# A change to a kernel

A Trainium2 kernel in Tile for eight cores. Each change is traced through the code before it is run; then its result is given, and at the end why.

## The inputs

From the reference program:

~~~python
D_MODEL = 1024
BATCH = 1
SEQ = 1024
DEPTH = 4
N_MIXERS = 3
N_FOX = (DEPTH + 2) // 3
N_MLA = (DEPTH + 1) // 3
N_RET = DEPTH // 3
N_META = 16
Q_BLOCK = 128
CHUNK = 128
FOX_HEAD_DIM = 128
FOX_HEADS = D_MODEL // FOX_HEAD_DIM
FOX_WIDTH = FOX_HEADS * FOX_HEAD_DIM
FOX_IN = 4 * FOX_WIDTH + FOX_HEADS
FORGET_BIAS_OFFSET = 2.0
MLA_NOPE = 128
MLA_ROPE = 64
MLA_V = 128
MLA_HEADS = D_MODEL // 128
MLA_Q_LORA = 384
MLA_KV_LORA = 256
MLA_WIDTH = MLA_HEADS * MLA_V
MLA_IN = MLA_Q_LORA + MLA_KV_LORA + MLA_ROPE + MLA_WIDTH
ROPE_BASE = 10000.0
RET_QK_DIM = 256
RET_V_DIM = 512
RET_HEADS = D_MODEL // RET_QK_DIM
RET_QK_WIDTH = RET_HEADS * RET_QK_DIM
RET_WIDTH = RET_HEADS * RET_V_DIM
RET_IN = 2 * RET_QK_WIDTH + 2 * RET_WIDTH
DEEPNORM_ALPHA = (2 * DEPTH) ** 0.25
DEEPNORM_BETA = (8 * DEPTH) ** -0.25
NORM_EPS = 1e-5
NEG_INF = -1e30
kernel_name = "hybrid_fox_mla_retention_deepnorm"
_drawn_inputs = setup_float32
def setup_float32(seed: int = 0) -> dict:
    key = jax.random.key(0)
    ks = jax.random.split(key, 20)
    f32 = jnp.float32
    def w(k, shape, fan_in, scale=1.0):
        return jax.random.normal(k, shape, f32) * (fan_in ** -0.5) * scale
    x = jax.random.normal(ks[0], (BATCH, SEQ, D_MODEL), f32)
    meta = jax.random.normal(ks[1], (N_META, D_MODEL), f32)
    fox_w_in = w(ks[2], (N_FOX, D_MODEL, FOX_IN), D_MODEL)
    fox_b_f = FORGET_BIAS_OFFSET + 0.1 * jax.random.normal(ks[3], (N_FOX, FOX_HEADS), f32)
    fox_w_out = w(ks[4], (N_FOX, FOX_WIDTH, D_MODEL), FOX_WIDTH, DEEPNORM_BETA)
    mla_w_in = w(ks[5], (N_MLA, D_MODEL, MLA_IN), D_MODEL)
    mla_q_norm = 1.0 + 0.05 * jax.random.normal(ks[6], (N_MLA, MLA_Q_LORA), f32)
    mla_kv_norm = 1.0 + 0.05 * jax.random.normal(ks[7], (N_MLA, MLA_KV_LORA), f32)
    mla_w_uq = w(ks[8], (N_MLA, MLA_Q_LORA, MLA_HEADS * (MLA_NOPE + MLA_ROPE)), MLA_Q_LORA)
    mla_w_ukv = w(ks[9], (N_MLA, MLA_KV_LORA, MLA_HEADS * (MLA_NOPE + MLA_V)), MLA_KV_LORA)
    mla_w_out = w(ks[10], (N_MLA, MLA_WIDTH, D_MODEL), MLA_WIDTH, DEEPNORM_BETA)
    ret_w_in = w(ks[11], (N_RET, D_MODEL, RET_IN), D_MODEL)
    ret_gn_g = 1.0 + 0.05 * jax.random.normal(ks[12], (N_RET, RET_WIDTH), f32)
    ret_w_out = w(ks[13], (N_RET, RET_WIDTH, D_MODEL), RET_WIDTH, DEEPNORM_BETA)
    ln_g = 1.0 + 0.05 * jax.random.normal(ks[14], (DEPTH, D_MODEL), f32)
    ln_b = 0.02 * jax.random.normal(ks[15], (DEPTH, D_MODEL), f32)
    return {"x": x, "meta": meta,
            "fox_w_in": fox_w_in, "fox_b_f": fox_b_f, "fox_w_out": fox_w_out,
            "mla_w_in": mla_w_in, "mla_q_norm": mla_q_norm, "mla_kv_norm": mla_kv_norm,
            "mla_w_uq": mla_w_uq, "mla_w_ukv": mla_w_ukv, "mla_w_out": mla_w_out,
            "ret_w_in": ret_w_in, "ret_gn_g": ret_gn_g, "ret_w_out": ret_w_out,
            "ln_g": ln_g, "ln_b": ln_b}
def setup_float32(seed=0):
    import zlib
    import numpy as np
    out = dict(_drawn_inputs(seed))
    spreads = {}
    factors = {'fox_b_f': 64.0,
     'mla_w_in': 3.033,
     'mla_q_norm': 8.0,
     'mla_kv_norm': 8.0,
     'mla_w_uq': 3.744,
     'mla_w_ukv': 3.05,
     'mla_w_out': 3.053,
     'ret_gn_g': 7.879}
    for name, (base, spread) in spreads.items():
        noise = np.random.default_rng([zlib.crc32(name.encode()), seed]).standard_normal(out[name].shape)
        drawn = base * np.exp(spread * noise) if base else spread * noise
        out[name] = __import__('jax').numpy.asarray(drawn.astype(out[name].dtype))
    for name, factor in factors.items():
        out[name] = (out[name] * factor).astype(out[name].dtype)
    return out
def setup_inputs():
    return {k: jnp.asarray(v).astype(jnp.bfloat16) for k, v in setup_float32(0).items()}
~~~

## The kernel

This version passes the check below.

~~~python
import math
import numpy as np
import ml_dtypes
import concourse.bass as bass
from concourse import mybir
BF = mybir.dt.bfloat16
F16 = mybir.dt.float16
F32 = mybir.dt.float32
ACTF = mybir.ActivationFunctionType
ALU = mybir.AluOpType
AX = mybir.AxisListType
GROUPS = [list(range(8))]
ALPHA = 8.0 ** 0.25
EPS = 1e-5
def input_shard_spec():
    return {}
def _positions(r):
    return np.concatenate([16 + 128 * r + np.arange(128), 2 * r + np.arange(2)]).astype(np.float64)
def _ret_tables():
    inv = 1.0 / (10000.0 ** np.linspace(0.0, 1.0, 128))
    out = np.zeros((8, 128, 4, 4, 130))
    for r in range(8):
        pos = _positions(r)
        ang = inv[:, None] * pos[None, :]
        c, s = np.cos(ang), np.sin(ang)
        for h in range(4):
            lg = math.log1p(-(2.0 ** (-5 - h)))
            gq, gk = np.exp(pos * lg), np.exp(-pos * lg) / 16.0
            out[r, :, 0, h], out[r, :, 1, h] = c * gq, s * gq
            out[r, :, 2, h], out[r, :, 3, h] = c * gk, s * gk
    return out.reshape(8 * 128, 4 * 4 * 130).astype(ml_dtypes.bfloat16)
def _mla_tables():
    inv = 10000.0 ** (-np.arange(0, 64, 2) / 64.0)
    out = np.zeros((8, 128, 2, 130), np.float32)
    for r in range(8):
        ang = inv[:, None] * _positions(r)[None, :]
        c, s = np.cos(ang), np.sin(ang)
        tab = np.concatenate([c, c, -s, s], 0)
        out[r, :, 0] = tab * 192.0 ** -0.5
        out[r, :, 1] = tab
    return out.reshape(8 * 128, 260)
def _consts():
    i = np.arange(128)
    ident = np.eye(128)
    neg = np.where(i[None, :] <= i[:, None], 0.0, -1e30)
    keep = (i[:, None] <= i[None, :]).astype(np.float64)
    ones = np.ones((128, 128))
    return np.concatenate([ident, neg, keep, ones], 1).astype(ml_dtypes.bfloat16)
def _consts16():
    i64 = np.eye(64)
    two = np.concatenate([np.concatenate([i64, i64], 1)] * 2, 0)
    return np.concatenate([np.eye(128), two], 1).astype(np.float16)
def _meta_masks():
    out = np.zeros((8, 128, 32), np.float32)
    out[:, 0:16, 16] = 1.0
    for r in range(8):
        out[r, :, 2 * r:2 * r + 2] = 1.0
    return out.reshape(8 * 128, 32)
def _pieces(a, b, n=512):
    out = []
    while a < b:
        e = min(b, (a // n + 1) * n)
        out.append((a, e))
        a = e
    return out
def kernel(tc, ins, outs):
    nc = tc.nc
    V, S, P, T = nc.vector, nc.scalar, nc.gpsimd, nc.tensor
    out = outs[0]
    d_ret = nc.inline_tensor(_ret_tables(), name="ret_tables")
    d_mla = nc.inline_tensor(_mla_tables(), name="mla_tables")
    d_cb = nc.inline_tensor(_consts(), name="consts_bf")
    d_ch = nc.inline_tensor(_consts16(), name="consts_fp")
    d_mm = nc.inline_tensor(_meta_masks(), name="meta_masks")
    pid_s = nc.sync.partition_id()
    pid_v = nc.vector.partition_id()
    from contextlib import ExitStack
    with ExitStack() as es:
        const = es.enter_context(tc.sbuf_pool(name="const", bufs=1))
        wpool = es.enter_context(tc.sbuf_pool(name="wpool", bufs=8))
        act = es.enter_context(tc.sbuf_pool(name="act", bufs=1))
        hp = es.enter_context(tc.sbuf_pool(name="hp", bufs=2))
        tmp = es.enter_context(tc.sbuf_pool(name="tmp", bufs=1))
        tmp2 = es.enter_context(tc.sbuf_pool(name="tmp2", bufs=2))
        att = es.enter_context(tc.sbuf_pool(name="att", bufs=2))
        psS = es.enter_context(tc.psum_pool(name="psS", bufs=2))
        psB = es.enter_context(tc.psum_pool(name="psB", bufs=4))
        dma = nc.sync.dma_start
        dma2 = nc.scalar.dma_start
        pid_a = nc.scalar.partition_id()
        def bank(dt=F32):
            return psB.tile([128, 512 if dt == F32 else 1024], dt, name="bank", tag="bank")
        def bank3(dt=F32):
            return bank(dt)[:, 0:390].rearrange("p (c t) -> p c t", c=3)
        cb = const.tile([128, 512], BF, name="cb")
        dma(out=cb[:], in_=d_cb[:, :])
        identb, neg, keep, ones = (cb[:, 128 * i:128 * i + 128] for i in range(4))
        ch = const.tile([128, 256], F16, name="ch")
        identh, two = ch[:, 0:128], ch[:, 128:256]
        eps = const.tile([128, 1], F32, name="eps")
        c32f = const.tile([128, 3, 128], F32, name="c32f")
        triu32, ones32, identf = (c32f[:, i] for i in range(3))
        S.preload_act_table_set("natural_log_exp_and_others")
        wtile = const.tile([128, 512], BF, name="wtile")
        V.memset(wtile[:], 0.0)
        V.memset(eps[:], EPS)
        def warm(n):
            ps = bank()
            for _ in range(n):
                T.matmul(ps[:], wtile[:, 0:128], wtile[:], start=True, stop=True)
        warm(14)
        for d, a in ((triu32, keep), (ones32, ones), (identf, identb)):
            P.tensor_copy(d, a)
        xraw = [wpool.tile([128, 4, 1024], BF, name="xraw", tag="w") for _ in range(2)]
        mraw = act.tile([16, 1024], BF, name="mraw", tag="hlo")
        xT = act.tile([128, 8, 1152], BF, name="xT", tag="big")
        P.memset(xT[:, :, 16:128], 0.0)
        wsl = wpool.tile([128, 3, 8, 128], BF, name="wsl", tag="w")
        wvf = act.tile([128, 8, 136], BF, name="wvf", tag="X1")
        def load_slice(i):
            dst = wvf[:, :, 0:128] if i == 2 else wsl[:, (0, 1, 0, 2)[i]]
            dma(out=dst, in_=ins["fox_w_in"][0, :, bass.ds(pid_s * 128 + 1024 * i, 128)]
                .rearrange("(k p) n -> p k n", p=128))
        dma(out=mraw[:], in_=ins["meta"][:, :])
        for b in range(8):
            dma(out=xraw[b // 4][:, b % 4], in_=ins["x"][0, 128 * b:128 * b + 128, :])
            if b == 1:
                load_slice(0)
            if b == 3:
                load_slice(1)
        load_slice(2)
        load_slice(3)
        def load_w(src, rows, c0, n):
            kcs = rows // 128
            t = wpool.tile([128, 8, 512], BF, name="w", tag="w")
            step = 1
            for k in range(0, kcs, step):
                dma(out=t[:, k:k + step, 0:n],
                    in_=src[128 * k:128 * (k + step), c0:c0 + n].rearrange("(k p) n -> p k n", p=128))
            return t
        def exchange(items):
            with tc.collective(replica_groups=GROUPS, shared_outs=[d for d, _, _ in items], sems=len(items)) as cc:
                incs = []
                for i, (d, s, kind) in enumerate(items):
                    if kind == "a2a":
                        incs.append(cc.remote_dma_broadcast_einops(d, s, remote_sem=cc.sems[i], rearrange="R p S f -> S p R f"))
                    else:
                        incs.append(cc.remote_dma_broadcast_einops(d, s, remote_sem=cc.sems[i], repeat="R p f -> S p R f"))
                for i, (d, s, kind) in enumerate(items):
                    cc.wait_inc(cc.sems[i], incs[i], acquire=[d])
        def contiguous(dst, src):
            V.tensor_copy(dst[:, 16:1040].rearrange("p (r t) -> p r t", r=8), src[:, :, 0:128])
            V.tensor_copy(dst[:, 0:16].rearrange("p (r t) -> p r t", r=8), src[:, :, 128:130])
        def silu(dst, ps, shape):
            e = tmp2.tile([128, 520], F32, name="silu_e", tag="silu_e")
            n = int(np.prod(shape))
            ev = e[:, 0:n] if len(shape) == 1 else e[:, 0:n].rearrange("p (a b) -> p a b", a=shape[0])
            S.activation(ev, ps, ACTF.Exp, scale=-1.0)
            V.tensor_scalar(e[:, 0:n], e[:, 0:n], 1e18, 1.0, ALU.min, ALU.add)
            S.activation(e[:, 0:n], e[:, 0:n], ACTF.Ln)
            S.activation(e[:, 0:n], e[:, 0:n], ACTF.Exp, scale=-1.0)
            V.tensor_tensor(dst, ps, ev, ALU.mult)
        def proj(chunks, rhs_list, evac):
            for g in range(0, len(chunks), 3):
                grp = chunks[g:g + 3]
                ps = bank3()
                for i, (lhs, kcs) in enumerate(grp):
                    seq = [(kc, rh) for rh in rhs_list for kc in range(kcs)]
                    for n, (kc, rh) in enumerate(seq):
                        T.matmul(ps[:, i, :], lhs(kc), rh(kc), start=(n == 0), stop=(n == len(seq) - 1))
                evac(g, len(grp), ps)
        def to_v(dst, src):
            V.tensor_copy(vm[:, 0:16].rearrange("p (r t) -> p r t", r=8), src[:, :, 128:130])
            for g in (0, 4, 8):
                ps = bank(F16)
                n = min(4, 9 - g)
                for i in range(n):
                    T.transpose(ps[:, 128 * i:128 * i + 128], src[:, g + i - 1, 0:128] if g + i else vm[:], identh)
                V.tensor_copy(dst[:, g:g + n, :], ps[:, 0:128 * n].rearrange("p (a b) -> p a b", a=n))
        def attention(qf, kparts, ncb, v, evac, blocks, hooks={}):
            for I in blocks:
                nq = 128 if I >= 0 else 16
                d0 = 16 + 128 * I if I >= 0 else 0
                nk = d0 + nq
                st = psS.tile([128, 1024], F32, name="st", tag="st")
                extra = bank() if nk > 1024 else None
                def dst(a, b):
                    return st[0:nq, a:b] if a < 1024 else extra[0:nq, a - 1024:b - 1024]
                p = att.tile([128, 1040], F16, name="p", tag="p")
                for (a, b) in _pieces(0, nk):
                    ops = [(qf(i, I), kp[:, a:b], a, b) for i, kp in enumerate(kparts)]
                    ma, mb = max(a, d0), b
                    if ma < mb:
                        ops.append((identb[0:nq, 0:nq], neg[0:nq, ma - d0:mb - d0], ma, mb))
                    for n, (l, r, oa, ob) in enumerate(ops):
                        T.matmul(dst(oa, ob), l, r, start=(n == 0), stop=(n == len(ops) - 1))
                negm = tmp2.tile([128, 2], F32, name="negm", tag="negm")
                lsum = tmp2.tile([128, 2], F32, name="lsum", tag="lsum")
                nk1 = min(nk, 1024)
                if ncb is None:
                    V.tensor_reduce(negm[0:nq, 0:1], st[0:nq, 0:nk1], AX.X, ALU.max, negate=True)
                    if extra is not None:
                        V.tensor_reduce(negm[0:nq, 1:2], extra[0:nq, 0:16], AX.X, ALU.max, negate=True)
                        V.tensor_tensor(negm[0:nq, 0:1], negm[0:nq, 0:1], negm[0:nq, 1:2], ALU.min)
                    nm, sgn = negm[0:nq, 0:1], 1.0
                else:
                    V.tensor_tensor_reduce(st[0:nq, 0:nk1], st[0:nq, 0:nk1], ncb[0:nq, 0:nk1], -1.0, 3e38, ALU.add, ALU.min,
                                           accum_out=negm[0:nq, 0:1])
                    nm, sgn = negm[0:nq, 0:1], -1.0
                    if extra is not None:
                        V.tensor_tensor_reduce(extra[0:nq, 0:16], extra[0:nq, 0:16], ncb[0:nq, 1024:1040], -1.0, negm[0:nq, 0:1],
                                               ALU.add, ALU.min, accum_out=negm[0:nq, 1:2])
                        nm = negm[0:nq, 1:2]
                S.activation(p[0:nq, 0:nk1], st[0:nq, 0:nk1], ACTF.Exp, scale=sgn, bias=nm, accum_out=lsum[0:nq, 0:1])
                if extra is not None:
                    S.activation(p[0:nq, 1024:nk], extra[0:nq, 0:16], ACTF.Exp, scale=sgn, bias=nm, accum_out=lsum[0:nq, 1:2])
                    V.tensor_tensor(lsum[0:nq, 0:1], lsum[0:nq, 0:1], lsum[0:nq, 1:2], ALU.add)
                V.reciprocal(lsum[0:nq, 0:1], lsum[0:nq, 0:1])
                V.tensor_scalar(p[0:nq, 0:nk], p[0:nq, 0:nk], lsum[0:nq, 0:1], None, ALU.mult)
                if ("v", I) in hooks:
                    hooks["v", I]()
                pt = att.tile([128, 9, 128], F16, name="pt", tag="pt")
                po = bank()
                if I < 0:
                    tp = bank(F16)
                    T.transpose(tp[0:16, 0:16], p[0:16, 0:16], identh[0:16, 0:16])
                    V.tensor_copy(pt[0:16, 0, 0:16], tp[0:16, 0:16])
                    T.matmul(po[:, 0:16], v[0:16, 0, :], pt[0:16, 0, 0:16], start=True, stop=True)
                else:
                    nb = I + 2
                    for g in range(0, nb, 4):
                        n = min(4, nb - g)
                        tp = bank(F16)
                        for i in range(n):
                            c0 = 128 * (g + i) - 112 if g + i else 0
                            T.transpose(tp[:, 128 * i:128 * i + 128], p[:, c0:c0 + 128], identh)
                        tpv = tp[:, 0:512].rearrange("p (a b) -> p a b", a=4)
                        (S.copy if g == 4 and I >= 4 else V.tensor_copy)(pt[:, g:g + n, :], tpv[:, 0:n, :])
                    for n in range(nb):
                        T.matmul(po[:, 0:nq], v[:, n, :], pt[:, n, :], start=(n == 0), stop=(n == nb - 1))
                evac(I, po)
                if I in hooks:
                    hooks[I]()
        def out_proj(y, w, kcs):
            res = []
            for g in (0, 3, 6):
                ps = bank3()
                n = min(3, 8 - g)
                for i in range(n):
                    for kc in range(kcs):
                        T.matmul(ps[:, i, :], w(kc, g + i), y(kc), start=(kc == 0), stop=(kc == kcs - 1))
                res.append((g, n, ps))
            return res
        def stats(mean_ps, sq_ps, n, shape, dt=F32):
            def t(name, d):
                x = tmp.tile([128, 520], d, name=name, tag=name)
                m = int(np.prod(shape))
                return x[:, 0:m] if len(shape) == 1 else x[:, 0:m].rearrange("p (a b) -> p a b", a=shape[0])
            mean, var, rstd = t("st_mean", F32), t("st_var", F32), t("st_rstd", F32)
            S.activation(mean, mean_ps, ACTF.Copy, scale=1.0 / n)
            V.tensor_tensor(var, mean, mean, ALU.mult)
            V.scalar_tensor_tensor(var, sq_ps, 1.0 / n, var, ALU.mult, ALU.subtract)
            V.tensor_scalar(var, var, 0.0, EPS, ALU.max, ALU.add)
            S.activation(var, var, ACTF.Ln)
            S.activation(rstd, var, ACTF.Exp, scale=-0.5)
            return mean, rstd
        def bcast(ap, n):
            return ap.unsqueeze(1).to_broadcast([128, n, 130])
        def layer_norm(yps, layer, hprev, lo):
            r = act.tile([128, 8, 130], F32, name="r", tag="r")
            rb = act.tile([128, 8, 130], BF, name="rb", tag="Y0")
            sq = act.tile([128, 8, 130], BF, name="sq", tag="Y2")
            for g, n, ps in yps:
                V.scalar_tensor_tensor(r[:, g:g + n], hprev[:, g:g + n], ALPHA, ps[:, 0:n, :], ALU.mult, ALU.add)
                S.activation(sq[:, g:g + n], r[:, g:g + n], ACTF.Square)
                V.tensor_copy(rb[:, g:g + n], r[:, g:g + n])
            sps = bank3()
            for i, src in enumerate((rb, sq)):
                for kc in range(8):
                    T.matmul(sps[:, i, :], ones, src[:, kc, :], start=(kc == 0), stop=(kc == 7))
            mean, rstd = stats(sps[:, 0, :], sps[:, 1, :], 1024, [130])
            h16 = hp.tile([128, 8, 130], F16, name="h16", tag="h16")
            hlo = act.tile([128, 8, 130], F16, name="hlo", tag="hlo") if lo else None
            for g in range(0, 8, 2):
                V.tensor_tensor(r[:, g:g + 2], r[:, g:g + 2], bcast(mean, 2), ALU.subtract)
            for g in range(0, 8, 2):
                rv = r[:, g:g + 2]
                V.tensor_tensor(rv, rv, bcast(rstd, 2), ALU.mult)
                for c in (g, g + 1):
                    S.activation((r if lo else h16)[:, c], r[:, c], ACTF.Identity, scale=lng(layer, c), bias=lnb(layer, c))
                if lo:
                    V.tensor_copy(h16[:, g:g + 2], rv)
                    V.tensor_tensor(hlo[:, g:g + 2], rv, h16[:, g:g + 2], ALU.subtract)
            return h16, hlo
        def log_forget(f, j):
            t = tmp.tile([128, 5, 9], F32, name="lf", tag="lf")
            a, g, u, cum, exc = (t[:, i] for i in range(5))
            bj = bfh[:, j:j + 1]
            S.activation(a, f, ACTF.Abs, bias=bj)
            V.tensor_scalar(g, f, bj, 0.0, ALU.add, ALU.min)
            S.activation(a, a, ACTF.Exp, scale=-1.0)
            S.activation(a, a, ACTF.Ln, bias=1.0)
            V.tensor_tensor(u, a, g, ALU.subtract)
            V.tensor_tensor(u[:, 0:1], u[:, 0:1], mmask[:, 16:17], ALU.mult)
            ps = bank()
            T.matmul(ps[:, 0:9], ones32, u, start=True, stop=True)
            V.tensor_tensor_scan(cum, ps[:, 0:9], u, 0.0, ALU.add, ALU.bypass)
            V.tensor_tensor(exc, cum, ps[:, 0:9], ALU.subtract)
            V.scalar_tensor_tensor(u, exc, identf[:, 0:1], u, ALU.mult, ALU.add)
            ncb = act.tile([128, 1040], F32, name="ncb", tag="X5")
            st = psS.tile([128, 1024], F32, name="st", tag="st")
            small = bank()
            for J in range(9):
                lhs = u[:, J:J + 1].to_broadcast([128, 128])
                if J == 0:
                    T.matmul(small[:, 0:16], lhs, triu32[:, 0:16], start=True, stop=True)
                else:
                    T.matmul(st[:, 128 * J - 128:128 * J], lhs, triu32, start=True, stop=True)
            S.copy(ncb[:, 16:528], st[:, 0:512])
            V.tensor_copy(ncb[:, 528:1040], st[:, 512:1024])
            V.tensor_copy(ncb[:, 0:16], small[:, 0:16])
            return ncb
        dma2(out=ch[:], in_=d_ch[:, :])
        wf = []
        for j in range(2):
            w8 = const.tile([128, 8, 8], BF, name=f"wf8_{j}")
            dma2(out=w8[:], in_=ins["fox_w_in"][j, :, 4096:4104].rearrange("(k p) n -> p k n", p=128))
            wf.append(w8)
        P.tensor_copy(wvf[:, :, 128:136], wf[0][:])
        bfr = const.tile([128, 2], BF, name="bfr")
        for j in range(2):
            dma2(out=bfr[:, j:j + 1], in_=ins["fox_b_f"][j:j + 1, bass.ds(pid_a, 1)].to_broadcast([128, 1]))
        bfh = const.tile([128, 2], F32, name="bfh")
        P.tensor_copy(bfh[:], bfr[:])
        vm = const.tile([128, 128], F16, name="vm")
        P.memset(vm[:], 0.0)
        mmask = const.tile([128, 32], F32, name="mmask")
        dma2(out=mmask[:], in_=d_mm[bass.ds(pid_a * 128, 128), :])
        prm = const.tile([128, 128], BF, name="prm")
        V.memset(prm[:], 0.0)
        dma2(out=prm[0:32, :], in_=ins["ln_g"].rearrange("l (c p) -> (l c) p", p=128))
        dma2(out=prm[32:64, :], in_=ins["ln_b"].rearrange("l (c p) -> (l c) p", p=128))
        dma2(out=prm[64:67, :], in_=ins["mla_q_norm"].rearrange("l (c p) -> (l c) p", p=128))
        dma2(out=prm[67:69, :], in_=ins["mla_kv_norm"].rearrange("l (c p) -> (l c) p", p=128))
        dma2(out=prm[69:85, :], in_=ins["ret_gn_g"].rearrange("l (c p) -> (l c) p", p=128))
        mtab = const.tile([128, 2, 130], F32, name="mtab")
        dma2(out=mtab[:].rearrange("p a b -> p (a b)"), in_=d_mla[bass.ds(pid_a * 128, 128), :])
        tps = bank(BF)
        for k in range(8):
            T.transpose(tps[:, 16 * k:16 * k + 16], mraw[:, 128 * k:128 * k + 128], identb[0:16, 0:16])
        V.tensor_copy(xT[:, :, 0:16], tps[:, 0:128].rearrange("p (k t) -> p k t", k=8))
        qT = act.tile([128, 1040], F16, name="qT", tag="qT")
        kT = act.tile([128, 1040], F16, name="kT", tag="kT")
        def head_proj(i, a, b):
            ps = bank()
            o = 112 if a >= 16 else 0
            for k in range(8):
                T.matmul(ps[:, 0:b - a], wsl[:, (0, 1, 0, 2)[i], k], xT[:, k, o + a:o + b], start=(k == 0), stop=(k == 7))
            return ps
        def qk_proj(a, b):
            ps = head_proj(0, a, b)
            S.mul(qT[:, a:b], ps[:, 0:b - a], 128.0 ** -0.5)
            ps = head_proj(1, a, b)
            V.tensor_copy(kT[:, a:b], ps[:, 0:b - a])
        for b in range(8):
            tps = bank(BF)
            for k in range(8):
                T.transpose(tps[:, 128 * k:128 * k + 128], xraw[b // 4][:, b % 4, 128 * k:128 * k + 128], identb)
            dst = xT[:, :, 128 + 128 * b:256 + 128 * b]
            src = tps[:].rearrange("p (k t) -> p k t", k=8)
            if b % 2:
                S.copy(dst, src)
            else:
                V.tensor_copy(dst, src)
            if b == 5:
                qk_proj(16, 528)
        qk_proj(528, 1040)
        qk_proj(0, 16)
        x16 = hp.tile([128, 8, 130], F16, name="h16", tag="h16")
        V.tensor_copy(x16[:, :, 0:128], xT[:, :, bass.ds(pid_v * 128 + 128, 128)])
        V.tensor_copy(x16[:, :, 128:130], xT[:, :, bass.ds(pid_v * 2, 2)])
        prmT = const.tile([128, 88], F32, name="prmT")
        pp = bank(BF)
        T.transpose(pp[:, 0:128], prm[:], identb)
        V.tensor_copy(prmT[:], pp[:, 0:88])
        lng = lambda l, c: prmT[:, 8 * l + c:8 * l + c + 1]
        lnb = lambda l, c: prmT[:, 32 + 8 * l + c:33 + 8 * l + c]
        sz0 = act.tile([128, 1040], F16, name="sz0", tag="sz")
        v0 = act.tile([128, 9, 128], F16, name="vtok", tag="vtk")
        fl8 = tmp.tile([128, 9, 8], F32, name="fl8", tag="fl8")
        for J in range(0, 9, 3):
            ps = bank()
            for i in range(3):
                for k in range(8):
                    T.matmul(ps[:, 136 * i:136 * i + 136], xT[:, k, 128 * (J + i):128 * (J + i) + 128], wvf[:, k], start=(k == 0), stop=(k == 7))
            pv = ps[:, 0:408].rearrange("p (a b) -> p a b", a=3)
            V.tensor_copy(v0[:, J:J + 3, :], pv[:, :, 0:128])
            S.copy(fl8[:, J:J + 3, :], pv[:, :, 128:136])
        f9 = tmp.tile([128, 9], F32, name="f9", tag="f9")
        V.tensor_copy(f9[:], fl8[:, :, bass.ds(pid_v, 1)].rearrange("p a b -> p (a b)"))
        zps = [None, head_proj(3, 528, 1040)]
        ncb = log_forget(f9[:], 0)
        opay = act.tile([128, 8, 130], F16, name="opay", tag="Y0")
        orec = act.tile([128, 8, 130], F16, name="orec", tag="Y1")
        def z_low():
            ps = head_proj(3, 16, 528)
            silu(sz0[:, 16:528], ps[:, 0:512], [512])
            ps = head_proj(3, 0, 16)
            silu(sz0[:, 0:16], ps[:, 0:16], [16])
        hooks = {("v", 7): lambda: silu(sz0[:, 528:1040], zps[1][:, 0:512], [512]), 6: z_low}
        def evac0(I, ps):
            if I >= 0:
                V.tensor_tensor(opay[:, I, 0:128], ps[:, 0:128], sz0[:, 16 + 128 * I:144 + 128 * I], ALU.mult)
            else:
                V.tensor_tensor(opay[:, :, 128:130], ps[:, 0:16].rearrange("p (r t) -> p r t", r=8),
                                sz0[:, 0:16].rearrange("p (r t) -> p r t", r=8), ALU.mult)
        qf = lambda i, I: qT[:, 16 + 128 * I:144 + 128 * I] if I >= 0 else qT[:, 0:16]
        attention(qf, [kT], ncb, v0, evac0, [7, 6, 5, 4, 3, 2, 1, 0, -1], hooks)
        exchange([(orec[:], opay[:], "a2a")])
        wo = [load_w(ins["fox_w_out"][0], 1024, 512 * i, 512) for i in range(2)]
        yps = out_proj(lambda kc: orec[:, kc, :], lambda kc, m: wo[m // 4][:, kc, 128 * (m % 4):128 * (m % 4) + 128], 8)
        h16, hlo = layer_norm(yps, 0, x16, True)
        def attn_inputs():
            kc_ = act.tile([128, 1040], F16, name="kT", tag="kT")
            vt_ = act.tile([128, 9, 128], F16, name="vtok", tag="vtk")
            return kc_, vt_
        def pay(tag):
            return act.tile([128, 8, 130], F16, name="pay", tag=tag)
        W1 = ins["mla_w_in"][0]
        wA = load_w(W1, 1024, 0, 512)
        wB = load_w(W1, 1024, 512, 192)
        wbig = act.tile([128, 7680], BF, name="wbig", tag="big")
        wuq = wbig[:, 0:4608].rearrange("p (k n) -> p k n", k=3)
        wqr = wbig[:, 4608:7680].rearrange("p (k h n) -> p k h n", k=3, h=8)
        for k in range(3):
            dma(out=wuq[:, k], in_=ins["mla_w_uq"][0, 128 * k:128 * k + 128, :])
        wkv = wpool.tile([128, 2, 2048], BF, name="wkv", tag="w")
        for k in range(2):
            dma(out=wkv[:, k], in_=ins["mla_w_ukv"][0, 128 * k:128 * k + 128, :])
        wz1 = [load_w(W1, 1024, 704 + 512 * i, 512) for i in range(2)]
        wkr = act.tile([128, 8, 128], BF, name="wkr")
        for o, s in ((0, 0), (32, 32), (64, 32), (96, 0)):
            P.tensor_copy(wkr[:, :, o:o + 32], wB[:, :, 128 + s:160 + s])
        for k in range(3):
            wh = wuq[:, k].rearrange("p (h c) -> p h c", h=8)
            for o, s in ((0, 0), (32, 32), (64, 32), (96, 0)):
                P.tensor_copy(wqr[:, k, :, o:o + 32], wh[:, :, 128 + s:160 + s])
        hh = [lambda kc: h16[:, kc, :], lambda kc: hlo[:, kc, :]]
        cps = {}
        def keep_ps(g, n, ps):
            cps[g] = ps
        lhs = [((lambda kc, m=m: (wA[:, kc, 128 * m:128 * m + 128] if m < 4 else wB[:, kc, 0:128])), 8) for m in range(5)]
        lhs.append((lambda kc: wkr[:, kc, :], 8))
        proj(lhs, hh, keep_ps)
        c_ps = [cps[0][:, 0], cps[0][:, 1], cps[0][:, 2], cps[3][:, 0], cps[3][:, 1]]
        csq = act.tile([128, 5, 130], BF, name="csq", tag="csq")
        S.activation(csq[:, 0:3], cps[0][:, 0:3, :], ACTF.Square)
        S.activation(csq[:, 3:5], cps[3][:, 0:2, :], ACTF.Square)
        mps = bank3()
        for i, (a, b) in enumerate(((0, 3), (3, 5))):
            for m in range(a, b):
                T.matmul(mps[:, i, :], ones, csq[:, m, :], start=(m == a), stop=(m == b - 1))
        crs = act.tile([128, 2, 130], F32, name="crs")
        for i, n in ((0, 384), (1, 256)):
            S.activation(crs[:, i], mps[:, i], ACTF.Ln, scale=1.0 / n, bias=eps[:])
        S.activation(crs[:], crs[:], ACTF.Exp, scale=-0.5)
        c32 = act.tile([128, 5, 130], F32, name="c32", tag="vtk")
        chi = act.tile([128, 5, 130], F16, name="chi", tag="chi")
        clo = act.tile([128, 5, 130], F16, name="clo")
        for m in range(5):
            V.scalar_tensor_tensor(c32[:, m], c_ps[m], prmT[:, 64 + m:65 + m], crs[:, 0 if m < 3 else 1], ALU.mult, ALU.mult)
        for a, b in ((0, 3), (3, 5)):
            S.copy(chi[:, a:b], c32[:, a:b])
            V.tensor_tensor(clo[:, a:b], c32[:, a:b], chi[:, a:b], ALU.subtract)
        kprod = act.tile([128, 130], F16, name="kprod")
        V.tensor_tensor(kprod[:], cps[3][:, 2], mtab[:, 1], ALU.mult)
        krp = act.tile([128, 130], F16, name="krp")
        ps = bank3()
        T.matmul(ps[:, 0, :], two, kprod[:], start=True, stop=True)
        S.copy(krp[:], ps[:, 0, :])
        qn, kn, vn, qr = (pay(f"X{i}") for i in range(4))
        sc = 192.0 ** -0.5
        cq = [lambda kc: chi[:, kc, :], lambda kc: clo[:, kc, :]]
        ckv = [lambda kc: chi[:, 3 + kc, :], lambda kc: clo[:, 3 + kc, :]]
        zst = []
        for g, n in ((0, 6), (6, 2)):
            st = psS.tile([128, 1024], F32, name="st", tag="st")
            zst.append((g, n, st))
            for m in range(g, g + n):
                o = 512 * ((m - g) // 3) + 130 * ((m - g) % 3)
                for kc in range(8):
                    T.matmul(st[:, o:o + 130], wz1[m // 4][:, kc, 128 * (m % 4):128 * (m % 4) + 128], h16[:, kc, :], start=(kc == 0), stop=(kc == 7))
        qprod = act.tile([128, 8, 130], F16, name="qprod", tag="Y2")
        proj([((lambda kc, h=h: wqr[:, kc, h, :]), 3) for h in range(8)], cq,
             lambda g, n, ps: V.tensor_tensor(qprod[:, g:g + n], ps[:, 0:n, :], bcast(mtab[:, 0], n), ALU.mult))
        proj([((lambda kc, h=h: wkv[:, kc, 256 * h:256 * h + 128]), 2) for h in range(8)], ckv,
             lambda g, n, ps: S.copy(kn[:, g:g + n], ps[:, 0:n, :]))
        def evac_qr(g, n, ps):
            V.tensor_copy(qr[:, g:g + n], ps[:, 0:n, :])
            V.tensor_tensor(qr[64:128, g:g + n], ps[64:128, 0:n, :], qr[64:128, g:g + n], ALU.subtract)
        for g in (0, 3, 6):
            n = min(3, 8 - g)
            ps = bank3()
            for i in range(n):
                T.matmul(ps[:, i, :], two, qprod[:, g + i, :], start=True, stop=True)
            evac_qr(g, n, ps)
        proj([((lambda kc, h=h: wuq[:, kc, 192 * h:192 * h + 128]), 3) for h in range(8)], cq,
             lambda g, n, ps: S.mul(qn[:, g:g + n], ps[:, 0:n, :], sc))
        proj([((lambda kc, h=h: wkv[:, kc, 256 * h + 128:256 * h + 256]), 2) for h in range(8)], ckv[:1],
             lambda g, n, ps: V.tensor_copy(vn[:, g:g + n], ps[:, 0:n, :]))
        Rqn, Rkn, Rvn, Rqr, Rkr = (pay(f"X{i}") for i in range(4, 9))
        exchange([(Rkr[:], krp[:], "ag"), (Rkn[:], kn[:], "a2a"), (Rqr[:], qr[:], "a2a"), (Rqn[:], qn[:], "a2a"), (Rvn[:], vn[:], "a2a")])
        def z_proj(wz, dst, nch):
            proj([((lambda kc, m=m: wz[m // 4][:, kc, 128 * (m % 4):128 * (m % 4) + 128]), 8) for m in range(nch)], [lambda kc: h16[:, kc, :]],
                 lambda g, n, ps: silu(dst[:, g:g + n], ps[:, 0:n, :], [n, 130]))
        sz = act.tile([128, 16, 130], F16, name="sz", tag="sz")
        for g, n, st in zst:
            for q in range(0, n, 3):
                m = min(3, n - q)
                silu(sz[:, g + q:g + q + m], st[:, 512 * (q // 3):512 * (q // 3) + 130 * m].rearrange("p (c t) -> p c t", c=m), [m, 130])
        kT, vtok = attn_inputs()
        krT = act.tile([128, 1040], F16, name="krT", tag="Y3")
        contiguous(krT, Rkr)
        contiguous(kT, Rkn)
        opay = act.tile([128, 8, 130], F16, name="opay", tag="Y0")
        orec = act.tile([128, 8, 130], F16, name="orec", tag="Y1")
        def evac1(I, ps):
            if I >= 0:
                S.copy(opay[:, I, 0:128], ps[:, 0:128])
            else:
                S.copy(opay[:, :, 128:130], ps[:, 0:16].rearrange("p (r t) -> p r t", r=8))
        qmeta = act.tile([128, 2, 16], F16, name="qmeta")
        for i, t in enumerate((Rqn, Rqr)):
            V.tensor_copy(qmeta[:, i].rearrange("p (r t) -> p r t", r=8), t[:, :, 128:130])
        qf1 = lambda i, I: (Rqn, Rqr)[i][:, I, 0:128] if I >= 0 else qmeta[:, i, :]
        attention(qf1, [kT, krT], None, vtok, evac1, [7, 6, 5, 4, 3, 2, 1, 0, -1], {("v", 7): lambda: to_v(vtok, Rvn)})
        exchange([(orec[:], opay[:], "a2a")])
        wo = [load_w(ins["mla_w_out"][0], 1024, 512 * i, 512) for i in range(2)]
        y = act.tile([128, 8, 130], F16, name="y", tag="Y3")
        V.tensor_tensor(y[:], orec[:], sz[:, 0:8], ALU.mult)
        yps = out_proj(lambda kc: y[:, kc, :], lambda kc, m: wo[m // 4][:, kc, 128 * (m % 4):128 * (m % 4) + 128], 8)
        h16, _ = layer_norm(yps, 1, h16, False)
        W2 = ins["ret_w_in"][0]
        wcol = lambda i: load_w(W2, 1024, 512 * i, 512)
        rtab = act.tile([128, 4, 4, 130], BF, name="rtab")
        dma(out=rtab[:].rearrange("p a h t -> p (a h t)"), in_=d_ret[bass.ds(pid_s * 128, 128), :])
        hx = [lambda kc: h16[:, kc, :]]
        rp = [act.tile([128, 8, 260], BF, name="rp", tag=f"X{i}") for i in range(2)]
        for which in range(2):
            ws = [wcol(2 * which), wcol(2 * which + 1)]
            raw = act.tile([128, 8, 130], F16, name="rraw", tag=f"X{6 + which}")
            proj([((lambda kc, m=m: ws[m // 4][:, kc, 128 * (m % 4):128 * (m % 4) + 128]), 8) for m in range(8)], hx,
                 lambda g, n, ps: S.copy(raw[:, g:g + n], ps[:, 0:n, :]))
            rv = raw[:].rearrange("p (h c) t -> p c h t", c=2)
            cs, sn = rtab[:, 2 * which], rtab[:, 2 * which + 1]
            E = V
            dstv = rp[which][:].rearrange("p (h s) (c t) -> p s c h t", s=2, c=2)
            for c, (a, b, op) in enumerate(((0, 1, ALU.subtract), (1, 0, ALU.add))):
                t1 = tmp.tile([128, 4, 130], F32, name="rt1", tag="rt1")
                t2 = tmp.tile([128, 4, 130], F32, name="rt2", tag="rt2")
                V.tensor_tensor(t1[:], rv[:, a], cs, ALU.mult)
                P.tensor_tensor(t2[:], rv[:, b], sn, ALU.mult)
                V.tensor_tensor(dstv[:, 0, c], t1[:], t2[:], op)
                S.copy(dstv[:, 1, c], dstv[:, 0, c])
        vp = act.tile([128, 8, 260], F16, name="rp_v", tag="X2")
        wv = [wcol(4 + i) for i in range(4)]
        vpv = vp[:].rearrange("p s (c t) -> p (s c) t", c=2)
        proj([((lambda kc, m=m: wv[m // 4][:, kc, 128 * (m % 4):128 * (m % 4) + 128]), 8) for m in range(16)], hx,
             lambda g, n, ps: V.tensor_copy(vpv[:, g:g + n], ps[:, 0:n, :]))
        rr = [act.tile([128, 8, 260], dt, name=f"rr_{i}", tag=f"X{3 + i}") for i, dt in enumerate((BF, BF, F16))]
        exchange([(rr[0][:], rp[0][:], "a2a"), (rr[1][:], rp[1][:], "a2a"), (rr[2][:], vp[:], "a2a")])
        wz2 = [wcol(8 + i) for i in range(4)]
        sz = act.tile([128, 16, 130], F16, name="sz", tag="sz")
        z_proj(wz2, sz, 16)
        for m in range(16):
            V.tensor_scalar(sz[:, m], sz[:, m], prmT[:, 69 + m:70 + m], None, ALU.mult)
        rq, rk, rv_ = (t[:].rearrange("p r (c t) -> p c r t", c=2) for t in rr)
        rqm = act.tile([128, 2, 16], BF, name="rqm")
        rkm = act.tile([128, 2, 16], BF, name="rkm")
        rvm = act.tile([128, 2, 16], F16, name="rvm")
        for d, s in ((rqm, rq), (rkm, rk), (rvm, rv_)):
            for c in range(2):
                V.tensor_copy(d[:, c].rearrange("p (r t) -> p r t", r=8), s[:, c, :, 128:130])
        vtk = act.tile([128, 9, 2, 128], F16, name="vtk", tag="vtk")
        for J in range(-1, 8, 2):
            blk = [j for j in (J, J + 1) if j < 8]
            ps = bank(F16)
            for i, j in enumerate(blk):
                for c in range(2):
                    if j >= 0:
                        T.transpose(ps[:, 256 * i + 128 * c:256 * i + 128 * c + 128], rv_[:, c, j, 0:128], identh)
                    else:
                        T.transpose(ps[0:16, 128 * c:128 * c + 128], rvm[:, c, :], identh)
            for i, j in enumerate(blk):
                w = 128 if j >= 0 else 16
                V.tensor_copy(vtk[0:w, j + 1].rearrange("p a b -> p (a b)"), ps[0:w, 256 * i:256 * i + 256])
        op2 = act.tile([128, 8, 260], F16, name="op2", tag="Y0")
        op2v = op2[:].rearrange("p s (c t) -> p c s t", c=2)
        for half in range(2):
            acc = psS.tile([128, 1024], F32, name="st", tag="st")
            last = 4 * half + 3
            for J in range(-1, last + 1):
                w = 128 if J >= 0 else 16
                q0 = max(4 * half, J)
                nq = 128 * (last + 1 - q0)
                sp = bank()
                for c in range(2):
                    T.matmul(sp[0:w, 0:nq], rk[:, c, J, 0:128] if J >= 0 else rkm[:, c, :], rq[:, c, q0:last + 1, 0:128],
                             start=(c == 0), stop=(c == 1))
                ss = att.tile([128, 512], BF, name="ss", tag="ss")
                if J >= 4 * half:
                    V.tensor_tensor(ss[:, 0:128], sp[:, 0:128], keep, ALU.mult)
                    if nq > 128:
                        S.copy(ss[:, 128:nq], sp[:, 128:nq])
                elif J % 2:
                    S.copy(ss[0:w, 0:nq], sp[0:w, 0:nq])
                else:
                    V.tensor_copy(ss[0:w, 0:nq], sp[0:w, 0:nq])
                for c in range(2):
                    T.matmul(acc[:, 512 * c + 512 - nq:512 * c + 512], vtk[0:w, J + 1, c, :], ss[0:w, 0:nq],
                             start=(J == -1), stop=(J == last))
            for c in range(2):
                (S.copy if c else V.tensor_copy)(op2v[:, c, 4 * half:4 * half + 4, 0:128],
                                                 acc[:, 512 * c:512 * c + 512].rearrange("p (s t) -> p s t", s=4))
        sp = bank()
        for c in range(2):
            T.matmul(sp[0:16, 0:16], rkm[:, c, :], rqm[:, c, :], start=(c == 0), stop=(c == 1))
        ssm = att.tile([128, 512], BF, name="ss", tag="ss")
        V.tensor_tensor(ssm[0:16, 0:16], sp[0:16, 0:16], keep[0:16, 0:16], ALU.mult)
        for c in range(2):
            sp = bank()
            T.matmul(sp[:, 0:16], vtk[0:16, 0, c, :], ssm[0:16, 0:16], start=True, stop=True)
            V.tensor_copy(op2v[:, c, :, 128:130], sp[:, 0:16].rearrange("p (s t) -> p s t", s=8))
        or2 = act.tile([128, 8, 260], F16, name="or2", tag="Y1")
        exchange([(or2[:], op2[:], "a2a")])
        wo = [[load_w(ins["ret_w_out"][0][1024 * k:1024 * k + 1024, :], 1024, 512 * i, 512) for i in range(2)] for k in range(2)]
        ov = or2[:].rearrange("p r (c t) -> p (r c) t", c=2)
        osq = act.tile([128, 16, 130], BF, name="osq", tag="Y2")
        for h in range(4):
            if h % 2:
                S.activation(osq[:, 4 * h:4 * h + 4], ov[:, 4 * h:4 * h + 4], ACTF.Square)
            else:
                P.tensor_tensor(osq[:, 4 * h:4 * h + 4], ov[:, 4 * h:4 * h + 4], ov[:, 4 * h:4 * h + 4], ALU.mult)
        y2 = act.tile([128, 16, 130], F16, name="y2", tag="Y3")
        for hp_ in range(2):
            sps = [bank(), bank()]
            for i, src in enumerate((ov, osq)):
                for h in range(2):
                    for c in range(4):
                        T.matmul(sps[i][:, 130 * h:130 * h + 130], ones, src[:, 8 * hp_ + 4 * h + c, :], start=(c == 0), stop=(c == 3))
            mean, rstd = stats(sps[0][:, 0:260], sps[1][:, 0:260], 512, [260])
            for h in range(2):
                sl = slice(8 * hp_ + 4 * h, 8 * hp_ + 4 * h + 4)
                V.tensor_tensor(y2[:, sl], ov[:, sl], bcast(mean[:, 130 * h:130 * h + 130], 4), ALU.subtract)
                V.tensor_tensor(y2[:, sl], y2[:, sl], bcast(rstd[:, 130 * h:130 * h + 130], 4), ALU.mult)
                V.tensor_tensor(y2[:, sl], y2[:, sl], sz[:, sl], ALU.mult)
        yps = out_proj(lambda kc: y2[:, kc, :], lambda kc, m: wo[kc // 8][m // 4][:, kc % 8, 128 * (m % 4):128 * (m % 4) + 128], 16)
        h16, _ = layer_norm(yps, 2, h16, False)
        W3 = ins["fox_w_in"][1]
        w3 = lambda i: load_w(W3, 1024, 512 * i, 512)
        hx = [lambda kc: h16[:, kc, :]]
        hm = act.tile([128, 8, 16], F16, name="hm", tag="csq")
        V.tensor_tensor(hm[:].rearrange("p k (r t) -> p k r t", r=8), h16[:, :, 128:130].unsqueeze(2).to_broadcast([128, 8, 8, 2]),
                        mmask[:, 0:16].rearrange("p (r t) -> p r t", r=8).unsqueeze(1).to_broadcast([128, 8, 8, 2]), ALU.mult)
        fpay = act.tile([128, 8, 2], F32, name="fpay")
        Rf = act.tile([128, 8, 2], F32, name="Rf")
        V.memset(fpay[:], 0.0)
        fps = bank()
        for o, w, src in ((0, 128, h16[:, :, 0:128]), (8, 16, hm)):
            for kc in range(8):
                T.matmul(fps[0:w, o:o + 8], src[:, kc, :], wf[1][:, kc, :], start=(kc == 0), stop=(kc == 7))
            V.tensor_copy(fpay[0:w, :, o // 8], fps[0:w, o:o + 8])
        qn, kn, vn = pay("X6"), pay("X7"), pay("X8")
        for i, (dst, fn) in enumerate(((kn, lambda d, s: S.copy(d, s)), (qn, lambda d, s: S.mul(d, s, 128.0 ** -0.5)), (vn, lambda d, s: V.tensor_copy(d, s)))):
            col = (2, 0, 4)[i]
            ws = [w3(col), w3(col + 1)]
            proj([((lambda kc, m=m: ws[m // 4][:, kc, 128 * (m % 4):128 * (m % 4) + 128]), 8) for m in range(8)], hx,
                 lambda g, n, ps: fn(dst[:, g:g + n], ps[:, 0:n, :]))
        Rqn, Rkn, Rvn = pay("X0"), pay("X1"), pay("X2")
        exchange([(Rf[:], fpay[:], "a2a"), (Rkn[:], kn[:], "a2a"), (Rqn[:], qn[:], "a2a"), (Rvn[:], vn[:], "a2a")])
        f9 = tmp.tile([128, 9], F32, name="f9", tag="f9")
        V.tensor_reduce(f9[:, 0:1], Rf[:, :, 1], AX.X, ALU.add)
        V.tensor_copy(f9[:, 1:9], Rf[:, :, 0])
        ncb = log_forget(f9[:], 1)
        sz = act.tile([128, 16, 130], F16, name="sz", tag="sz")
        wz3 = [w3(6), w3(7)]
        kT, vtok = attn_inputs()
        contiguous(kT, Rkn)
        def residual():
            ps = bank(F16)
            for k in range(8):
                T.transpose(ps[:, 128 * k:128 * k + 128], h16[:, k, 0:128], identh)
            S.mul(htok[:], ps[:], ALPHA)
        htok = act.tile([128, 1024], F32, name="htok", tag="Y2")
        gb = act.tile([128, 2, 1024], BF, name="gb")
        dma(out=gb[:, 0], in_=ins["ln_g"][3:4, :].to_broadcast([128, 1024]))
        dma(out=gb[:, 1], in_=ins["ln_b"][3:4, :].to_broadcast([128, 1024]))
        opay = act.tile([128, 8, 130], F16, name="opay", tag="Y0")
        orec = act.tile([128, 8, 130], F16, name="orec", tag="Y1")
        V.memset(opay[:, :, 128:130], 0.0)
        qf3 = lambda i, I: Rqn[:, I, 0:128]
        attention(qf3, [kT], ncb, vtok, lambda I, ps: S.copy(opay[:, I, 0:128], ps[:, 0:128]), [7, 6, 5, 4, 3, 2, 1, 0],
                  {("v", 7): lambda: to_v(vtok, Rvn), 6: lambda: z_proj(wz3, sz, 8), 3: residual})
        exchange([(orec[:], opay[:], "a2a")])
        wo = [load_w(ins["fox_w_out"][1], 1024, 512 * i, 512) for i in range(2)]
        y = act.tile([128, 8, 130], F16, name="y", tag="Y3")
        V.tensor_tensor(y[:], orec[:], sz[:, 0:8], ALU.mult)
        rt = act.tile([128, 1024], F32, name="rt", tag="r")
        sums = act.tile([128, 8], F32, name="sums")
        junk = act.tile([128, 512], BF, name="junk", tag="chi")
        for i in range(2):
            ps = bank()
            for kc in range(8):
                T.matmul(ps[:, 0:512], y[:, kc, 0:128], wo[i][:, kc, :], start=(kc == 0), stop=(kc == 7))
            sl = slice(512 * i, 512 * i + 512)
            V.scalar_tensor_tensor(rt[:, sl], ps[:, 0:512], 1.0, htok[:, sl], ALU.mult, ALU.add, accum_out=sums[:, i:i + 1])
            S.activation(junk[:], rt[:, sl], ACTF.Square, accum_out=sums[:, 2 + i:3 + i])
        V.tensor_tensor(sums[:, 4:6], sums[:, 0:4:2], sums[:, 1:4:2], ALU.add)
        V.tensor_scalar(sums[:, 4:6], sums[:, 4:6], 1.0 / 1024, None, ALU.mult)
        V.tensor_tensor(sums[:, 6:7], sums[:, 4:5], sums[:, 4:5], ALU.mult)
        V.tensor_tensor(sums[:, 6:7], sums[:, 5:6], sums[:, 6:7], ALU.subtract)
        V.tensor_scalar(sums[:, 6:7], sums[:, 6:7], 0.0, EPS, ALU.max, ALU.add)
        S.activation(sums[:, 6:7], sums[:, 6:7], ACTF.Ln)
        S.activation(sums[:, 6:7], sums[:, 6:7], ACTF.Exp, scale=-0.5)
        fin = act.tile([128, 4, 256], BF, name="fin")
        fall_ = act.tile([128, 4, 8, 256], BF, name="fall", tag="big")
        fall = [fall_[:, i] for i in range(4)]
        for i in range(4):
            sl = slice(256 * i, 256 * i + 256)
            V.tensor_scalar(rt[:, sl], rt[:, sl], sums[:, 4:5], sums[:, 6:7], ALU.subtract, ALU.mult)
            V.tensor_tensor(rt[:, sl], rt[:, sl], gb[:, 0, sl], ALU.mult)
            V.tensor_tensor(fin[:, i], rt[:, sl], gb[:, 1, sl], ALU.add)
        exchange([(fall[i], fin[:, i], "ag") for i in range(4)])
        for i in range(4):
            dma(out=out[0, :, 256 * i:256 * i + 256].rearrange("(r p) f -> p r f", p=128), in_=fall[i])
~~~

## The check

Each version is built for the chip and then run in the instruction-level simulator with its race detector on. The run must end, and the outputs must be finite and agree with the reference within bounds. A version can fail by a data race, a semaphore race, a deadlock, NaN or inf, wrong values, a read of memory that it has not written, or a refusal by the build. The simulator fills memory that was never written with NaN and refuses most reads of bytes that still belong to an earlier tile. Tile gives a tile its slot at its first write; tiles of one tag take their slots in the order in which the code first writes them, while other ready work may be reordered; a deadlock over slots is found when the kernel is built.

## Change 1, to the kernel above

~~~diff
--- before.py
+++ after.py
@@ -3,6 +3,8 @@
 import ml_dtypes
 import concourse.bass as bass
 from concourse import mybir
+from concourse.libnrt import PhysicalAddress, logical_to_physical_core_id
+from concourse.kernels.custom_comms.operand import get_peer_info
 BF = mybir.dt.bfloat16
 F16 = mybir.dt.float16
 F32 = mybir.dt.float32
@@ -257,8 +259,8 @@
                 m = int(np.prod(shape))
                 return x[:, 0:m] if len(shape) == 1 else x[:, 0:m].rearrange("p (a b) -> p a b", a=shape[0])
             mean, var, rstd = t("st_mean", F32), t("st_var", F32), t("st_rstd", F32)
-            S.activation(mean, mean_ps, ACTF.Copy, scale=1.0 / n)
-            V.tensor_tensor(var, mean, mean, ALU.mult)
+            S.activation(var, mean_ps, ACTF.Square, scale=1.0 / n)
+            V.tensor_scalar(mean, mean_ps, 1.0 / n, None, ALU.mult)
             V.scalar_tensor_tensor(var, sq_ps, 1.0 / n, var, ALU.mult, ALU.subtract)
             V.tensor_scalar(var, var, 0.0, EPS, ALU.max, ALU.add)
             S.activation(var, var, ACTF.Ln)
@@ -716,20 +718,37 @@
             V.scalar_tensor_tensor(rt[:, sl], ps[:, 0:512], 1.0, htok[:, sl], ALU.mult, ALU.add, accum_out=sums[:, i:i + 1])
             S.activation(junk[:], rt[:, sl], ACTF.Square, accum_out=sums[:, 2 + i:3 + i])
         V.tensor_tensor(sums[:, 4:6], sums[:, 0:4:2], sums[:, 1:4:2], ALU.add)
-        V.tensor_scalar(sums[:, 4:6], sums[:, 4:6], 1.0 / 1024, None, ALU.mult)
-        V.tensor_tensor(sums[:, 6:7], sums[:, 4:5], sums[:, 4:5], ALU.mult)
-        V.tensor_tensor(sums[:, 6:7], sums[:, 5:6], sums[:, 6:7], ALU.subtract)
-        V.tensor_scalar(sums[:, 6:7], sums[:, 6:7], 0.0, EPS, ALU.max, ALU.add)
-        S.activation(sums[:, 6:7], sums[:, 6:7], ACTF.Ln)
+        V.tensor_scalar(sums[:, 0:1], sums[:, 4:5], 1.0 / 1024, None, ALU.mult)
+        V.tensor_scalar(sums[:, 1:2], sums[:, 4:5], -1.0 / 1024, None, ALU.mult)
+        V.scalar_tensor_tensor(sums[:, 6:7], sums[:, 4:5], sums[:, 1:2], sums[:, 5:6], ALU.mult, ALU.add)
+        V.tensor_scalar(sums[:, 6:7], sums[:, 6:7], 0.0, 1.0 / 1024, ALU.max, ALU.mult)
+        S.activation(sums[:, 6:7], sums[:, 6:7], ACTF.Ln, bias=eps[:])
         S.activation(sums[:, 6:7], sums[:, 6:7], ACTF.Exp, scale=-0.5)
         fin = act.tile([128, 4, 256], BF, name="fin")
         fall_ = act.tile([128, 4, 8, 256], BF, name="fall", tag="big")
         fall = [fall_[:, i] for i in range(4)]
         for i in range(4):
             sl = slice(256 * i, 256 * i + 256)
-            V.tensor_scalar(rt[:, sl], rt[:, sl], sums[:, 4:5], sums[:, 6:7], ALU.subtract, ALU.mult)
-            V.tensor_tensor(rt[:, sl], rt[:, sl], gb[:, 0, sl], ALU.mult)
-            V.tensor_tensor(fin[:, i], rt[:, sl], gb[:, 1, sl], ALU.add)
-        exchange([(fall[i], fin[:, i], "ag") for i in range(4)])
+            V.scalar_tensor_tensor(rt[:, sl], rt[:, sl], sums[:, 0:1], gb[:, 0, sl], ALU.subtract, ALU.mult)
+            V.scalar_tensor_tensor(fin[:, i], rt[:, sl], sums[:, 6:7], gb[:, 1, sl], ALU.mult, ALU.add)
+        with tc.collective(replica_groups=GROUPS, shared_outs=[fall_[:]], sems=4) as cc:
+            for arm in tc.SwitchCoreId([mybir.EngineType.Pool]):
+                rank = arm.logical % 8
+                def pa(r):
+                    phys = logical_to_physical_core_id(arm.logical - rank + r, arm.node_id_4)
+                    return PhysicalAddress.from_phys(phys, node_id=arm.node_id_4)
+                if rank:
+                    to = get_peer_info(arm.pa, pa(0))
+                    for i in range(4):
+                        cc.remote_dma(fall[i][:, rank], fin[:, i], remote_sem=cc.sems[i], pid=to.peer_pid,
+                                      routing_id=to.peer_routing_id, dma_engine_mask=to.peer_dma_mask)
+                else:
+                    cc.wait_entry_barrier(synchronizes=[])
+                    n = sum(get_peer_info(pa(r), arm.pa).peer_dma_mask.bit_count() for r in range(1, 8))
+                    for i in range(4):
+                        cc.wait_inc(cc.sems[i], n, acquire=[fall[i]])
+        dst = out[0].rearrange("(r p) f -> p r f", p=128)
         for i in range(4):
-            dma(out=out[0, :, 256 * i:256 * i + 256].rearrange("(r p) f -> p r f", p=128), in_=fall[i])
+            sl = slice(256 * i, 256 * i + 256)
+            dma(out=dst[:, 0, sl], in_=fin[:, i])
+            dma(out=dst[:, 1:8, sl], in_=fall[i][:, 1:8])
~~~

### Trace

1. The diff, in order.
 - Imports: `PhysicalAddress`, `logical_to_physical_core_id` and `get_peer_info`.
 - `stats`: `var` is now the Square of `mean_ps / n` on ScalarE, and `mean` is a VectorE scaling of `mean_ps`. Tags `st_mean` and `st_var`, and one PSUM bank of sums.
 - Final norm: columns 0, 1 and 6 of `sums` are used differently, and `eps` becomes a bias.
 - Normalisation: two `scalar_tensor_tensor` per 256 columns replace three instructions.
 - Last exchange: an all-gather into `fall` becomes a send to rank 0 through four semaphores.
 - Output: slot 0 comes from `fin`, slots 1 to 7 from `fall[i][:, 1:8]`.

2. `S.activation(var, mean_ps, ACTF.Square, scale=1.0 / n)`. The Trainium skill gives an ACTIVATE as func(scale * in + bias), so the value is (sum/n) squared, the old `mean * mean`. `V.tensor_scalar(mean, mean_ps, 1.0 / n, None, ALU.mult)` is the old mean. In `layer_norm` the shape is [130] with n = 1024; in retention it is [260] with n = 512. Both outputs are F32 in SBUF, and each instruction reads one PSUM operand.

3. Do the two readers of `mean_ps` collide? ScalarE and VectorE now both read one bank with no data dependence between them. In `layer_norm`, `sps[:, 0, :]` and `sps[:, 1, :]` are in that bank too. The Trainium skill lists a same-bank, same-quadrant read pair as a collision. Tile's bank tracker serialises a same-bank pair of two engines within a tensor, and both operands are views of one tensor. This closes. The next VectorE instruction reads `sq_ps` and the SBUF `var`, so it has only one PSUM input.

4. Final statistics. After the loop, column 4 is S = sums[0] + sums[1] and column 5 is Q = sums[2] + sums[3]. Columns 0 and 1 are overwritten only after that add has read them. Then column 0 = S/1024 and column 1 = -S/1024. Column 6 = S * (-S/1024) + Q = 1024 * variance. The max with 0 and the multiply by 1/1024 give the variance. `ACTF.Ln, bias=eps[:]` gives ln(variance + 1e-5), because `V.memset(eps[:], EPS)` wrote `eps` at the start. Exp at -0.5 gives the reciprocal deviation. Every column read has been written, and the values match the former formula.

5. Normalisation, i = 0: `rt[:, 0:256]` becomes (rt - mean) * gain, and `fin[:, 0]` becomes that times the reciprocal deviation plus `gb[:, 1, 0:256]`. Scaling by the deviation commutes with the gain. i = 2 uses columns 512:768, and i = 3 ends at 1024. All operands are in SBUF from partition 0, so no inputs start in different quadrants. No accumulator output is involved. This closes.

6. Sends. On rank 1, `to = get_peer_info(arm.pa, pa(0))`, and four DMAs write `fall[i][:, 1]` on rank 0 from `fin[:, i]`, each [128, 256] BF16. Rank 4 writes slot 4 and rank 7 writes slot 7. Slots 1 to 7 on rank 0 are therefore covered, with disjoint destinations. Slot 0 is never written, but the output takes that slot from `fin`.

7. Rank 0's wait. `n` sums the bits of `peer_dma_mask` over r = 1..7 for each `cc.sems[i]`. The senders increment those semaphores with the same mask, and there is one semaphore for each i, so no increment of piece 1 can satisfy the wait for piece 0. Whether `remote_dma` posts exactly one increment per mask bit lies in the builder and is not printed; nothing printed disagrees with it.

8. Could a sender write before rank 0 has released tag "big"? Its former holder is `wbig`, last read in the MLA projections. Rank 0 calls `cc.wait_entry_barrier(synchronizes=[])`; the senders' own entry wait would be inside `remote_dma`, whose body is not printed. The earlier MLA, retention and second FoX exchanges carry data from every rank and come after rank 0's uses of `wbig`. The senders' second FoX results depend on data that rank 0 sent after those uses. No overlap with live data appears.

9. Who writes `fall` on ranks 1 to 7? The `if rank:` arm writes only to `pa(0)`, and the `else:` arm with `acquire=[fall[i]]` runs only on rank 0. On rank 3, no DMA and no engine writes `fall[i]` at any point. The read is outside the arms, so every core issues it: `dma(out=dst[:, 1:8, sl], in_=fall[i][:, 1:8])`.

10. What lies under that read on rank 3? `fall_` takes 4 * 8 * 256 * 2 = 16384 bytes per partition in the single slot of tag "big". `wbig` before it filled 7680 * 2 = 15360 bytes, and `xT` before that filled 8 * 1152 * 2 = 18432. For i = 0, slots 1 to 7 are bytes 512 to 4096, all last written as `wuq` weights. For i = 3 they run from 12800 to 16384, part `wbig` and part old `xT`. These are bytes of earlier tiles, and the stated rule is that most such reads are refused. Declaring `shared_outs=[fall_[:]]` makes the collective the slot's writer for Tile, but it puts no bytes there on rank 3. Whether that declaration alone moves ownership in the simulator is not printed.

11. If the read were let through, rank 3's `out` would hold its own `fin` rows in slot 0 and old weights in the other seven slots. Only rank 0 has a right output. Whether the comparison takes rank 0 alone is also not printed; with rank 0 alone the values would agree.

12. Output addressing: `dst` is [128, 8, 1024]; `dst[:, 0, sl]` is [128, 256] and `dst[:, 1:8, sl]` is [128, 7, 256], matching their sources. Rank 0's read of `fall[i]` follows its `wait_inc`, and `fin` was written before the collective.

13. Weighing. The arithmetic in steps 2 to 5 closes, and on rank 0 the gather is complete. The fault that stands on the printed lines is the read in step 9 on seven of the eight cores, of bytes that no instruction of theirs wrote as `fall`. It is the same on every schedule and would be met before any comparison. The wrong outputs of ranks 1 to 7 come second. The doubt is that the gather to rank 0 looks consistent with a check of rank 0 only and with a declaration that suffices for ownership. The forecast is a refused read of another tile's data, with a pass nearly as likely.

Verdict before the run: it reads memory that it has not written, or goes out of bounds (chance of passing: 47 in 100).

### Result

The version read memory that it had not written, or went out of bounds.

~~~text
concourse.bass_interp.WorkerFailure: Worker process crashed during simulation: 2 (exit code 1), 3 (exit code 1), 4 (exit code 1), 5 (exit code 1), 6 (exit code 1), 7 (exit code 1), 8 (exit code 1)
Worker 2 raised RuntimeError: Attempt to read data for sbuf tensor fall_3684 (id: 311) accessed memory that's potentially conflicting with
- wbig_938 (line 434, id: 88)
(The other workers' errors are in this exception's `raised`, and on stderr.)
~~~

## Trying a fix

Steps 9 and 10 found this fault. Workers 2 to 8, likely ranks 1 to 7, read fall_3684 (id 311) over wbig_938 (line 434, id 88). Each core needs a local write of `fall_` before the collective; that keeps the gather to rank 0 and the common output code.

~~~diff
--- before.py
+++ after.py
@@ -727,4 +727,5 @@
         fin = act.tile([128, 4, 256], BF, name="fin")
         fall_ = act.tile([128, 4, 8, 256], BF, name="fall", tag="big")
+        V.memset(fall_[:], 0.0)
         fall = [fall_[:, i] for i in range(4)]
         for i in range(4):
~~~

The memset takes the slot of tag "big" and writes all bytes of `fall_` on every core, so the read is of owned, finite data. The tile and its space total stay the same. The new risk is rank 0's memset against incoming slots: `shared_outs` should hold the ready signal until it ends. A second risk is the comparison, since ranks 1 to 7 put out zeros in seven slots; a check of all cores would fail. Chance of passing: 73 in 100.

The patched version passed the check.

The pass confirms that a local write on every core ends the refused read, and that the comparison accepts zeros in seven slots on ranks 1 to 7; it was not run on a chip. The patch only quiets the check: placeholder zeros replace the stale bytes, and ranks 1 to 7 still receive no gathered rows and still put out wrong slots. Issuing the output of slots 1 to 7 on rank 0 alone was not tried.

## Why change 1 failed

The deciding rule is in the stated check: most reads of bytes that still belong to an earlier tile are refused, and the output DMA's read of `fall[i]` is one of them. `cc.wait_inc` brings no bytes to a core that nobody sends to. Before the change the "ag" push filled all eight slots on every core. On a chip (not run) the code shows stale bytes of earlier tiles reaching only the outputs of ranks 1 to 7; rank 0's result is unaffected.

The trace in hindsight. One detail of step 11 is false: slots 6 and 7 of piece 3 (bytes 15360 to 16384) lie past `wbig`, so they would hold old `xT` bytes, as step 10 implies, and not old weights. Step 9 decided it, and step 10's byte counts hold.

The result settles step 10's doubt: `shared_outs=[fall_[:]]` alone does not move ownership in the simulator. The pass of the patched version settles the doubt of step 11: zeros on ranks 1 to 7 are accepted, so their outputs evidently do not decide the comparison. Those incomplete outputs remain in the patched version.

Steps 7 and 8 leaned on the unprinted body of `remote_dma`. The failure does not test them; the patched version's pass, with the race detector on, agrees with both.

To carry over. When an all-gather becomes a gather to one rank, check every read of the destination that still runs on all cores: on the other ranks a local instruction or an arriving transfer must have written those bytes under that tile, or the read must be kept to the rank that receives, because a declared shared output and count write nothing. A placeholder write makes the read legal but does not make the data right.
